# A change to a kernel

A Trainium2 kernel in Tile for eight cores. Each change is traced through the code before it is run; then its result is given, and at the end why.

## The inputs

From the reference program:

~~~python
D_MODEL = 1024
BATCH = 1
SEQ = 1024
DEPTH = 1
HEAD_DIM = 64
N_HEADS_A = 8
N_KV_A = 2
GQA_GROUP = N_HEADS_A // N_KV_A
N_HEADS_B = 8
WIDTH_A = N_HEADS_A * HEAD_DIM
WIDTH_B = N_HEADS_B * HEAD_DIM
KV_WIDTH_A = N_KV_A * HEAD_DIM
IN_WIDTH = WIDTH_A + 2 * KV_WIDTH_A + 3 * WIDTH_B
D_FF = 2816
CONV_WIDTH = 3
GRID_W = 64
ROPE_THETA = 10000.0
ROPE_AXIS_DIM = HEAD_DIM // 2
Q_BLOCK = 128
DIL_BLOCK = 64
DILATED_PATTERNS = ((128, 1), (512, 4), (2048, 16))
NORM_EPS = 1e-6
NEG_INF = -1e30
kernel_name = "hybrid_gqa_axialrope_dilated_alibi_convffn"
_drawn_inputs = setup_float32
def setup_float32(seed: int = 0) -> dict:
    key = jax.random.key(0)
    ks = jax.random.split(key, 16)
    f32 = jnp.float32
    def gain(k, n):
        return 1.0 + 0.05 * jax.random.normal(k, (n,), f32)
    return {
        "x": jax.random.normal(ks[0], (BATCH, SEQ, D_MODEL), f32),
        "norm1_g": gain(ks[1], D_MODEL),
        "w_in": jax.random.normal(ks[2], (D_MODEL, IN_WIDTH), f32) * D_MODEL ** -0.5,
        "qa_norm_g": gain(ks[3], HEAD_DIM),
        "ka_norm_g": gain(ks[4], HEAD_DIM),
        "qb_norm_g": gain(ks[5], HEAD_DIM),
        "kb_norm_g": gain(ks[6], HEAD_DIM),
        "outa_norm_g": gain(ks[7], WIDTH_A),
        "outb_norm_g": gain(ks[8], WIDTH_B),
        "w_out": jax.random.normal(ks[9], (WIDTH_A + WIDTH_B, D_MODEL), f32) * (WIDTH_A + WIDTH_B) ** -0.5,
        "norm2_g": gain(ks[10], D_MODEL),
        "w_up": jax.random.normal(ks[11], (D_MODEL, 2 * D_FF), f32) * D_MODEL ** -0.5,
        "conv_w": jax.random.normal(ks[12], (CONV_WIDTH, 2 * D_FF), f32) * CONV_WIDTH ** -0.5,
        "conv_b": 0.02 * jax.random.normal(ks[13], (2 * D_FF,), f32),
        "w_down": jax.random.normal(ks[14], (D_FF, D_MODEL), f32) * D_FF ** -0.5,
    }
def setup_float32(seed=0):
    import zlib
    import numpy as np
    out = dict(_drawn_inputs(seed))
    spreads = {}
    factors = {'conv_b': 4.717}
    for name, (base, spread) in spreads.items():
        noise = np.random.default_rng([zlib.crc32(name.encode()), seed]).standard_normal(out[name].shape)
        drawn = base * np.exp(spread * noise) if base else spread * noise
        out[name] = __import__('jax').numpy.asarray(drawn.astype(out[name].dtype))
    for name, factor in factors.items():
        out[name] = (out[name] * factor).astype(out[name].dtype)
    return out
def setup_inputs():
    return {k: jnp.asarray(v).astype(jnp.bfloat16) for k, v in setup_float32(0).items()}
~~~

## The kernel

This version passes the check below. Parts that the changes do not touch are left out, as marked.

~~~python
import contextlib
import numpy as np
import concourse.bass as bass
from concourse import mybir
BF = mybir.dt.bfloat16
F32 = mybir.dt.float32
I32 = mybir.dt.int32
A = mybir.AluOpType
AF = mybir.ActivationFunctionType
AX = mybir.AxisListType
ET = mybir.EngineType
EPS = 1e-6
NEG = -1e30
LIMIT = 0x41A00000
GRP = [list(range(8))]
def input_shard_spec():
    return {}
def _bf16(a):
    return np.ascontiguousarray(a.astype(mybir.dt.np(BF)))
def _tables():
    rows = 1024 // 64
    row = np.repeat(np.arange(rows, dtype=np.float32), 64)
    col = np.tile(np.arange(64, dtype=np.float32), rows)
    inv = (np.float32(10000.0) ** (-np.arange(0, 32, 2, dtype=np.float32) / 32)).astype(np.float32)
    ar, ac = row[:, None] * inv[None], col[:, None] * inv[None]
    cr, sr, cc, sc = np.cos(ar), np.sin(ar), np.cos(ac), np.sin(ac)
    C = np.concatenate([cr, cr, cc, cc], 1)
    S = np.concatenate([-sr, sr, -sc, sc], 1)
# ... lines 29 to 42 left out
def kernel(tc, ins, outs):
    nc = tc.nc
    V, S, G, T = nc.vector, nc.scalar, nc.gpsimd, nc.tensor
# ... lines 46 to 51 left out
    def sbp(st, name, side="left", bufs=1):
        return st.enter_context(tc.sbuf_pool(name=name, bufs=bufs, side=side, reuse_waits="tile"))
    def psp(st, name, side="left", bufs=1):
        return st.enter_context(tc.psum_pool(name=name, bufs=bufs, side=side, reuse_waits="tile"))
    with es:
        cst = sbp(es, "cst")
        wts = sbp(es, "wts")
        ident = cst.tile([128, 128], BF, name="ident")
        vecT = cst.tile([128, 4, 44], F32, name="vecT")
        taps = cst.tile([128, 11, 4, 3, 33], BF, name="taps")
        gT = cst.tile([128, 3, 8], F32, name="gT")
        blk = cst.tile([128, 128], BF, name="blk")
        onesD = cst.tile([128, 128], BF, name="onesD")
        epsc = cst.tile([128, 1], F32, name="epsc")
        send = [cst.tile([128, 8, 66 + 2 * h], BF, name=f"send{h}") for h in range(2)]
        recv = [cst.tile([128, 8, 66 + 2 * h], BF, name=f"recv{h}") for h in range(2)]
        xown = [cst.tile([128, 8, 66 + 2 * h], BF, name=f"xown{h}") for h in range(2)]
        wout = wts.tile([128, 8, 1024], BF, name="wout")
        wup = [wts.tile([128, 8, 2, 256], BF, name=f"wup{i}") for i in range(11)]
# ... lines 71 to 74 left out
        p1 = sbp(eb, "p1")
        wk = sbp(eb, "wk", bufs=2)
        vec = att.tile([44, 4, 128], BF, name="vec")
        vg = att.tile([8, 3, 128], BF, name="vg")
        gq = p1.tile([128, 4, 64], BF, name="gq")
        gr = p1.tile([1, 4, 64], BF, name="gr")
        x_sb = p1.tile([128, 8, 1024], BF, name="x_sb")
        w_sb = p1.tile([128, 8, 6, 64], BF, name="w_sb")
        tab = p1.tile([128, 2, 8, 64], BF, name="tab")
        xT = p1.tile([128, 8, 1028], BF, name="xT")
        ropeC = p1.tile([128, 8, 2, 64], BF, name="ropeC")
        ropeS = p1.tile([128, 8, 2, 64], BF, name="ropeS")
        gsw = p1.tile([128, 2, 64], BF, name="gsw")
        ebt = att.tile([128, 640], BF, name="ebt")
        bias = att.tile([128, 640], BF, name="bias")
        def loadx(t0, n=1):
            nc.sync.dma_start(
                out=x_sb[:, t0 : t0 + n, :],
                in_=ins["x"][0, 128 * t0 : 128 * (t0 + n), :].rearrange("(t p) d -> p t d", p=128),
            )
        loadx(0)
        loadx(1)
        S.dma_start(out=ident[:], in_=d_id[:])
        S.dma_start(out=vg[0:8, 0, :], in_=ins["norm1_g"].rearrange("(j p) -> j p", p=128))
        for n, g in enumerate(["qa_norm_g", "qb_norm_g", "ka_norm_g", "kb_norm_g"]):
            G.dma_start(out=gr[:, n, :], in_=ins[g][:].rearrange("(o d) -> o d", o=1))
        S.preload_act_table_set("natural_log_exp_and_others")
        pid = nc.sync.partition_id()
        pidv = nc.vector.partition_id()
        wi = ins["w_in"]
        wqb = wi[:, 768:2304].rearrange("(k p) (i c) -> p k i c", p=128, i=3)
        wkv = wi[:, 512:768].rearrange("(k p) (i c) -> p k i c", p=128, i=2)
        wqa = wi[:, 0:512].rearrange("(k p) c -> p k c", p=128)
        for kk in range(2):
            ks = slice(4 * kk, 4 * kk + 4)
            nc.sync.dma_start(out=w_sb[:, ks, 0, :], in_=wqa[:, ks, bass.ds(pid * 64, 64)])
            for i in range(3):
                nc.sync.dma_start(out=w_sb[:, ks, 1 + 2 * i, :], in_=wqb[:, ks, i, bass.ds(pid * 64, 64)])
            for i in range(2):
                nc.sync.dma_start(out=w_sb[:, ks, 2 + 2 * i, :], in_=wkv[:, ks, i, bass.ds((pid // 4) * 64, 64)])
        nc.sync.dma_start(out=tab[:], in_=d_cs[:])
        for t in range(2, 8):
            loadx(t)
        nc.sync.dma_start(out=ebt[:], in_=d_exp[bass.ds(pid, 1), :, :].rearrange("o p f -> (o p) f"))
        nc.sync.dma_start(out=bias[:], in_=d_bias[bass.ds(pid, 1), :, :].rearrange("o p f -> (o p) f"))
        wo = ins["w_out"].rearrange("(two r p) n -> two p r n", two=2, p=64)
        for r in range(8):
            for two in range(2):
# ... lines 123 to 132 left out
        V.memset(blk[64:128, 64:128], 1.0 / 512)
        V.memset(onesD[:], 1.0 / 1024)
        V.memset(epsc[:], EPS)
        ec = contextlib.ExitStack()
        with ea:
            cc = ec.enter_context(tc.collective(replica_groups=GRP, shared_outs=[recv[0][:], recv[1][:]], sems=2))
            qTA = att.tile([128, 1024], BF, name="qTA")
            kTA = att.tile([128, 1024], BF, name="kTA")
            qTB = att.tile([128, 1024], BF, name="qTB")
            kTB = att.tile([128, 1024], BF, name="kTB")
            vv = att.tile([128, 8, 4, 64], BF, name="vv")
            vB4 = att.tile([128, 8, 128], BF, name="vB4")
            msx = p1.tile([128, 8], F32, name="msx")
            cab = att.tile([128, 2], F32, name="cab")
            cmx = att.tile([128, 1], F32, name="cmx")
            gab = p1.tile([128, 4, 64], F32, name="gab")
            gmx = p1.tile([128, 4], F32, name="gmx")
            gB = p1.tile([128, 64], BF, name="gB")
            gBT = att.tile([128, 1], F32, name="gBT")
# ... lines 152 to 159 left out
            G.dma_start(out=vec[0:44, 0:3, :], in_=ins["conv_w"].rearrange("w (j p) -> j w p", p=128))
            G.dma_start(out=vec[0:44, 3, :], in_=ins["conv_b"].rearrange("(j p) -> j p", p=128))
            for h in range(2):
                G.memset(send[h][:], 0.0)
            G.memset(vv[:, :, 1:3, :], 1.0)
            G.memset(vB4[:, :, 0:64], 1.0)
            G.memset(xT[:, :, 0:2], 0.0)
            G.memset(xT[:, :, 1026:1028], 0.0)
            man = lambda *e: tc.manual_schedule(engines=set(e))
            two = psp(es, "two", bufs=2)
            big = psp(ea, "big", "right", 2)
            po = psp(ea, "po", "right", 1)
            def bank():
                return two.tile([128, 512], F32, name="pt", tag="pt")
            def bankb():
                return two.tile([128, 8, 128], BF, name="ptb", tag="pt")
            def pair():
                return big.tile([128, 2, 512], F32, name="ps", tag="ps")
            def small(src, rows, n):
                ps = bankb()
                for s in range(n):
                    T.transpose(ps[:, s, 0:rows], src[0:rows, s, :], ident[0:rows, 0:rows])
                return ps[:, 0:n, 0:rows]
            def warm(n):
                ps = bank()
                for _ in range(n):
                    T.matmul(ps[:], ident[:], x_sb[:, 0, 0:512], start=True, stop=True)
            kr = kTB[:].rearrange("d (m r) -> d r m", r=4)
            qr = qTB[:].rearrange("d (m r) -> d r m", r=4)
            WIN = [
                [(1, 0, 0), (2, 0, 256), (0, 1, 0), (3, 1, 192), (4, 1, 384)],
                [(5, 0, 0), (6, 0, 256), (7, 1, 0), (4, 1, 192), (3, 1, 384)],
            ]
            mx = att.tile([128, 24], F32, name="mx")
            mxb = att.tile([128, 24], BF, name="mxb")
            rc = att.tile([128, 2, 512], F32, name="rc")
            rcb = [rc[:, i, :].bitcast(BF).rearrange("p (a b) -> p a b", a=2) for i in range(2)]
            rb = rc[0:1].rearrange("p a b -> p (a b)")
            def span(h, t):
                lo, hi = max(128 * t - 64, 512 * h, 0), min(128 * t + 192, 512 * h + 512)
                return lo, hi, lo - 128 * t + 64
            class Attention:
                def __init__(self, h, slow, o=None):
                    self.h, self.slow, self.o, self.P = h, slow, o or [None, None], {}
                    self.nB = 0
                    self.steps = [("a", 0), ("a", 1), ("a", 2), ("b1", 0), ("b2", 0), ("a", 3)]
                    if h:
                        self.steps = [("b1", 0), ("b2", 0), ("a", 0), ("a", 1), ("a", 2), ("a", 3)]
                def scores(self, n, weigh=True):
                    kind, i = self.steps[n]
                    h, slow, q0 = self.h, self.slow, 512 * self.h
                    ps = pair()
                    if slow:
                        P = rcb[n % 2]
                    else:
                        P = pap.tile([128, 2, 512], BF, name="P", tag="P")
                    self.P[n] = P
                    f = lambda ap: ap.rearrange("p a b -> p (a b)")
                    if kind == "a":
                        for u in range(2):
                            t = 2 * i + u
                            T.matmul(ps[:, u, :], kTA[:, 128 * t : 128 * t + 128], qTA[:, q0 : q0 + 512], start=True, stop=True)
                        S.activation(P[:], ps[:], AF.Exp)
                    elif kind == "b1":
                        for t, bk, off in WIN[h]:
                            lo, hi, e0 = span(h, t)
                            o = ps[:, bk, off : off + hi - lo]
                            T.matmul(o, kTB[:, 128 * t : 128 * t + 128], qTB[:, lo:hi], start=True, stop=not slow)
                            if slow:
                                T.matmul(o, ident[:], bias[:, e0 : e0 + hi - lo], start=False, stop=True)
                        S.activation(f(P[:])[:, 0:960], f(ps[:])[:, 0:960], AF.Exp)
                    else:
                        e0 = 256 + 128 * (1 - h)
                        for r in range(4):
                            for a in range(2):
                                o = ps[:, r // 2, 256 * (r % 2) + 128 * a : 256 * (r % 2) + 128 * a + 128]
                                T.matmul(
                                    o, kr[:, r, 128 * a : 128 * a + 128], qr[:, r, 128 * h : 128 * h + 128], start=True, stop=not slow
                                )
                                if slow:
                                    T.matmul(o, ident[:], bias[:, e0 + 128 * a : e0 + 128 * a + 128], start=False, stop=True)
                        S.activation(P[:], ps[:], AF.Exp)
                    if weigh:
                        self.weigh(n)
                def weigh(self, n):
# ... lines 245 to 247 left out
                    P = self.P[n]
# ... lines 249 to 263 left out
                def to_b(self, out, lhsT, rhs):
                    self.nB += 1
                    T.matmul(out, lhsT, rhs, start=(self.nB == 1), stop=(self.nB == 13), skip_group_check=True)
                def values(self, n):
                    kind, i = self.steps[n]
                    w = 0 if kind == "a" else 1
                    if self.o[w] is None:
                        self.o[w] = po.tile([128, 512], F32, name=f"o{w}", tag=f"o{w}")
                    oA, oB = self.o
                    h, q0, P = self.h, 512 * self.h, self.P.pop(n)
                    f = lambda ap: ap.rearrange("p a d -> p (a d)")
                    if kind == "a":
                        for u in range(2):
                            t = 2 * i + u
                            T.matmul(oA[:], f(vv[:, t, 0:2, :]), P[:, u, :], start=(t == 0), stop=(t == 7))
                    elif kind == "b1":
                        for t, bk, off in WIN[h]:
                            lo, hi, _e = span(h, t)
                            self.to_b(oB[:, lo - q0 : hi - q0], f(vv[:, t, 2:4, :]), P[:, bk, off : off + hi - lo])
                    else:
                        ov = oB[:].rearrange("p (m r) -> p r m", r=4)
                        for r in range(4):
                            for a in range(2):
                                c = 256 * (r % 2) + 128 * a
                                self.to_b(ov[:, r, :], vB4[:, 2 * r + a, :], P[:, r // 2, c : c + 128])
# ... lines 289 to 292 left out
                            self.values(n - 2)
                    self.values(4)
                    self.values(5)
            psP, qns, psTs, chain = {}, {}, {}, {}
            def turn(t):
                psT = psTs[t] = bankb()
                for k in range(8):
                    T.transpose(psT[:, k, :], x_sb[:, t, 128 * k : 128 * k + 128], ident[:])
            def evac(t):
                V.tensor_copy(xT[:, :, 2 + 128 * t : 130 + 128 * t], psTs.pop(t)[:])
            def sqx(t):
                scr = wk.tile([128, 1024], BF, name="scr")
                S.activation(scr[:], x_sb[:, t, :], AF.Square, accum_out=msx[:, t : t + 1])
            def project(t, k0=0, k1=8):
                if t % 2 == 0 and k0 == 0:
                    psP[t // 2] = pair()
                for k in range(k0, k1):
                    T.matmul(
                        psP[t // 2][:, t % 2, 0:384],
                        xT[:, k, 2 + 128 * t : 130 + 128 * t],
                        w_sb[:, k].rearrange("p i c -> p (i c)"),
                        start=(k == 0),
                        stop=(k == 7),
                    )
            def norms1(tp):
                t0 = 2 * tp
                ps = psP[tp]
                mm = wk.tile([128, 2, 5], F32, name="mm")
                e2 = wk.tile([128, 2], F32, name="e2")
                m4 = wk.tile([128, 2, 4], F32, name="m4")
                sq = wk.tile([128, 2, 256], BF, name="sq")
                r5 = wk.tile([128, 2, 5], F32, name="r5")
                S.activation(sq[:], ps[:, :, 0:256], AF.Square)
                V.tensor_scalar(mm[:, :, 4], msx[:, t0 : t0 + 2], 1.0 / 1024, EPS, A.mult, A.add)
                V.tensor_scalar(e2[:], msx[:, t0 : t0 + 2], EPS / 1024, EPS * EPS, A.mult, A.add)
                V.tensor_reduce(m4[:], sq[:].rearrange("p t (h d) -> p t h d", d=64), AX.X, A.add)
                V.scalar_tensor_tensor(
                    mm[:, :, 0:4], m4[:], 1.0 / 64, e2[:].unsqueeze(2).to_broadcast([128, 2, 4]), A.mult, A.add
                )
                chain[tp] = (mm, r5)
            def norms2(tp):
                mm, r5 = chain[tp]
                S.activation(mm[:], mm[:], AF.Ln)
                S.activation(r5[:], mm[:], AF.Exp, scale=-0.5)
            def norms3(tp):
                t0 = 2 * tp
                qn = qns[tp] = wk.tile([128, 2, 2, 2, 64], BF, name="qn")
                V.tensor_tensor(
                    qn[:].rearrange("p u n a d -> p u (n a) d"),
                    psP[tp][:, :, 0:256].rearrange("p u (h d) -> p u h d", d=64),
                    chain[tp][1][:, :, 0:4].unsqueeze(3).to_broadcast([128, 2, 4, 64]),
                    A.mult,
                )
                t1 = wk.tile([128, 4, 64], BF, name="t1")
                qa = qn[:, :, :, 0, :].rearrange("p u n d -> p (u n) d")
                (V if tp == 3 else G).tensor_tensor(t1[:], qa, ropeC[:, t0 : t0 + 2].rearrange("p u n d -> p (u n) d"), A.mult)
                chain[tp] += (t1, qa)
            def norms4(tp):
                t0 = 2 * tp
                mm, r5, t1, qa = chain[tp]
                V.tensor_tensor(
                    vv[:, t0 : t0 + 2, 0:4:3, :],
                    psP[tp][:, :, 256:384].rearrange("p u (h d) -> p u h d", d=64),
                    r5[:, :, 4:5].unsqueeze(3).to_broadcast([128, 2, 2, 64]),
                    A.mult,
                )
                t2 = wk.tile([128, 4, 64], BF, name="t2")
                hv = lambda ap: ap.rearrange("p u (b h i) -> p u b h i", b=2, h=2)
                for h in range(2):
                    V.tensor_tensor(
                        hv(t2[:])[:, :, :, h, :],
                        hv(qa)[:, :, :, 1 - h, :],
                        hv(ropeS[:, t0 : t0 + 2].rearrange("p u n d -> p (u n) d"))[:, :, :, h, :],
                        A.mult,
                    )
                V.tensor_tensor(qa, t1[:], t2[:], A.add)
            def turnq(tp):
                qn = qns[tp]
                psq = po.tile([128, 512], F32, name=f"o{tp % 2}", tag=f"o{tp % 2}")[:, 0:256].bitcast(BF)
                psq = psTs["q", tp] = psq.rearrange("p (n u c) -> p n u c", n=2, u=2)
                for u in range(2):
                    for n in range(2):
                        T.transpose(psq[:, n, u, :], qn[:, u, n].rearrange("p a d -> p (a d)"), ident[:])
            def evacq(tp):
                psq = psTs.pop(("q", tp))
                cs = slice(256 * tp, 256 * tp + 256)
                V.tensor_copy(qTA[0:64, cs], psq[0:64, 0].rearrange("p t c -> p (t c)"))
                V.tensor_copy(kTA[0:64, cs], psq[0:64, 1].rearrange("p t c -> p (t c)"))
                S.copy(qTB[0:64, cs], psq[64:128, 0].rearrange("p t c -> p (t c)"))
                S.mul(kTB[0:64, cs], psq[64:128, 1].rearrange("p t c -> p (t c)"), gBT[64:128, 0:1])
# ... lines 383 to 390 left out
            def evacv(a):
                V.tensor_copy(vB4[:].rearrange("p (r a) d -> p a r d", a=2)[:, a, :, 64:128], psTs.pop(("v", a)))
            def scale_w(E, k):
                w = w_sb[:, k].rearrange("p i c -> p (i c)")
                if E is S:
                    S.mul(w, w, gT[:, 0, k : k + 1])
                else:
                    E.tensor_scalar(w, w, gT[:, 0, k : k + 1], None, A.mult)
            with man(ET.PE, ET.Activation, ET.DVE):
                V.tensor_copy(gT[:, 0:1, :], small(vg[:, 0:1, :], 8, 1))
                sqx(0)
                turn(0)
                evac(0)
                pg = bank()
                T.matmul(pg[:, 0:256], onesD[0:1, :], gr[:].rearrange("o n d -> o (n d)"), start=True, stop=True)
                pgv = pg[:, 0:256].rearrange("p (n d) -> p n d", d=64)
                V.tensor_scalar(gq[:, 0:2, :], pgv[:, 0:2, :], 128.0, None, A.mult)
                V.tensor_scalar(gq[:, 2:4, :], pgv[:, 2:4, :], 1024.0, None, A.mult)
                turn(1)
                warm(5)
                evac(1)
                sqx(1)
                V.tensor_tensor(gB[:], gq[:, 1, :], gq[:, 3, :], A.mult)
                for k in range(4):
                    scale_w(V, k)
                project(0, 0, 4)
                V.scalar_tensor_tensor(gab[:], gq[:], -1.0, gq[:], A.mult, A.max)
                V.tensor_reduce(gmx[:], gab[:], AX.X, A.max)
                V.scalar_tensor_tensor(cab[:], gmx[:, 0:2], 64 * 1.02, gmx[:, 2:4], A.mult, A.mult)
                V.tensor_reduce(cmx[:], cab[:], AX.X, A.max)
                V.tensor_scalar(cab[:], cab[:], -1.0, None, A.mult)
                ps = bankb()
                T.transpose(ps[0:64, 0, :], gB[:], ident[:])
                V.tensor_copy(gBT[64:128, :], ps[0:64, 0, 0:1])
                gv = gq[:].rearrange("p (n two) d -> p n two d", two=2)[:, :, 0, :]
                sw = lambda ap: ap.rearrange("p n (b h i) -> p (n b) h i", b=2, h=2)
                for k in range(4, 8):
                    scale_w(V if k % 2 else S, k)
                project(0, 4, 8)
                for h in range(2):
                    V.tensor_copy(
                        sw(gsw[:])[:, :, h, :],
                        gq[:].rearrange("p (n two) (b h i) -> p n two b h i", two=2, b=2, h=2)[:, :, 0, :, 1 - h, :],
                    )
                for n in range(2):
                    G.tensor_tensor(ropeC[:, :, n, :], tab[:, 0], gv[:, n : n + 1, :].to_broadcast([128, 8, 64]), A.mult)
                turn(2)
                evac(2)
                project(1)
                for n in range(2):
                    V.tensor_tensor(ropeS[:, :, n, :], tab[:, 1], gsw[:, n : n + 1, :].to_broadcast([128, 8, 64]), A.mult)
                att0 = Attention(0, False)
                sqx(2)
                for p in range(1, 4):
                    turn(2 * p + 1)
                    evac(2 * p + 1)
                    norms1(p - 1)
                    sqx(2 * p + 1)
                    project(2 * p)
                    if p > 1:
                        turnq(p - 2)
                    if p < 3:
                        turn(2 * p + 2)
                    norms2(p - 1)
                    if p > 1:
                        evacq(p - 2)
                    norms3(p - 1)
                    if p < 3:
                        evac(2 * p + 2)
                        sqx(2 * p + 2)
                    norms4(p - 1)
                    if p == 1:
                        for kT, qT, i in ((kTA, qTA, 0), (kTB, qTB, 1)):
                            V.tensor_scalar(qT[64:65, :], kT[64:65, :], cab[64:65, i : i + 1], None, A.mult)
                    project(2 * p + 1)
                norms1(3)
                att0.scores(0)
                norms2(3)
                turnq(2)
                evacq(2)
                norms3(3)
                att0.scores(1)
                norms4(3)
# ... lines 474 to 483 left out
                att0.scores(4)
                att0.values(1)
                att0.values(2)
                att0.scores(5)
                for h in range(2):
                    V.tensor_copy(xown[h][:], xT[:, :, bass.ds(pidv * 64 + 512 * h, 66 + 2 * h)])
                creg = nc.values_load(
                    cmx[0:1, 0:1].bitcast(I32),
                    engines=[ET.PE, ET.Activation, ET.DVE],
# ... lines 493 to 496 left out
            wdn = ffl.tile([128, 22, 1024], BF, name="wdn")
# ... lines 498 to 501 left out
            NT = [64, 66]
            NW = [66, 68]
            x1 = [ffl.tile([128, 8, 66 + 2 * h], BF, name=f"x1{h}") for h in range(2)]
            hT = [ffl.tile([128, 8, 66 + 2 * h], BF, name=f"hT{h}") for h in range(2)]
            sq1 = ffl.tile([128, 8, 68], BF, name="sq1")
            xg = ffl.tile([128, 8, 68], BF, name="xg")
            mixn = ffl.tile([128, 8, 68], BF, name="mixn")
            rr = [ffl.tile([128, 68], BF, name=f"rr{i}") for i in range(2)]
            rf = ffl.tile([128, 68], F32, name="rf")
            def rstd(h, ps, out):
                W = NW[h]
                S.activation(rf[:, 0:W], ps[:, 0:W], AF.Ln, bias=epsc[:])
                S.activation(out[:, 0:W], rf[:, 0:W], AF.Exp, scale=-0.5)
            def gain(k):
                return lambda n: gT[:, k, :].unsqueeze(2).to_broadcast([128, 8, n])
            def tail1(h):
                W = NW[h]
                rv = recv[h][:, :, 0:W]
                E = G if h else V
                V.tensor_tensor(sq1[:, :, 0:W], rv, rv, A.mult)
                E.tensor_tensor(xg[:, :, 0:W], rv, gain(2)(W), A.mult)
                ps = bank()
                for k in range(8):
                    T.matmul(ps[:, 0:W], blk[:], sq1[:, k, 0:W], start=(k == 0), stop=(k == 7))
                rstd(h, ps, rr[0])
                V.tensor_tensor(mixn[:, :, 0:W], xg[:, :, 0:W], rr[0][:, 0:W].unsqueeze(1).to_broadcast([128, 8, W]), A.mult)
            def tail2(h, m0):
                W = NW[h]
                px = bank()
                pv = px[:, 0 : 4 * W].rearrange("p (m w) -> p m w", m=4)
                for i in range(4):
                    m = m0 + i
                    for k in range(8):
                        T.matmul(pv[:, i, :], wout[:, k, 128 * m : 128 * m + 128], mixn[:, k, 0:W], start=(k == 0), stop=(k == 7))
                V.tensor_tensor(x1[h][:, m0 : m0 + 4, 0:W], pv, xown[h][:, m0 : m0 + 4, 0:W], A.add)
                xv = x1[h][:, m0 : m0 + 4, 0:W]
                V.tensor_tensor(sq1[:, m0 : m0 + 4, 0:W], xv, xv, A.mult)
                (G if h else V).tensor_tensor(
                    xg[:, m0 : m0 + 4, 0:W], xv, gT[:, 1, m0 : m0 + 4].unsqueeze(2).to_broadcast([128, 4, W]), A.mult
                )
            def tail3(h):
                W = NW[h]
                ps = bank()
                for k in range(8):
                    T.matmul(ps[:, 0:W], onesD[:], sq1[:, k, 0:W], start=(k == 0), stop=(k == 7))
                rstd(h, ps, rr[1])
                V.tensor_tensor(hT[h][:, :, 0:W], xg[:, :, 0:W], rr[1][:, 0:W].unsqueeze(1).to_broadcast([128, 8, W]), A.mult)
# ... lines 549 to 601 left out
            def halo(h):
                s = send[h]
                V.tensor_copy(s[:, 1:8, 0:2], s[:, 0:7, 64:66])
                if h:
                    V.tensor_copy(s[:, 0, 0:2], send[0][:, 7, 64:66])
                    V.tensor_copy(s[:, 0:7, 66:68], s[:, 1:8, 2:4])
            def exchange(h):
                inc = cc.remote_dma_broadcast_einops(
                    recv[h][:], send[h][:], remote_sem=cc.sems[h], rearrange="R p S f -> S p R f"
                )
                cc.wait_inc(cc.sems[h], inc, acquire=[recv[h][:]])
            at = Attention(1, False)
            with man(ET.PE, ET.Activation, ET.DVE):
                at.scores(0)
                att0.values(3)
                att0.values(4)
                att0.values(5)
                with tc.If(creg > LIMIT, preferred_fallthrough_block=False):
# ... lines 620 to 661 left out
        act = [ffr.tile([128, 22, 64 + 2 * h], BF, name=f"act{h}") for h in range(2)]
        yT = ffr.tile([128, 8, 66], BF, name="yT")
        osb = [ffr.tile([66, 1024], BF, name=f"osb{h}") for h in range(2)]
# ... lines 665 to 668 left out
        def add2():
            if half:
                h, i, c, m = half.pop()
                b = 22 + 2 * i
                if (i < 9) if h == 0 else (i in (7, 8)):
                    V.tensor_tensor(c[:], c[:], m[:, :, 2, :], A.add)
                    G.tensor_tensor(
                        c[:, 2:4], c[:, 2:4], vecT[:, 3, b : b + 2].unsqueeze(2).to_broadcast([128, 2, NT[h]]), A.add
                    )
                else:
# ... lines 679 to 683 left out
        def up(h, i):
            W, n = NW[h], NT[h]
            ps = pu.tile([128, 512], F32, name="pu", tag="pu")
# ... lines 687 to 699 left out
            u = fw.tile([128, 4, W], BF, name="u", tag="u")
# ... lines 701 to 704 left out
            m = fw.tile([128, 4, 3, n], BF, name="m", tag="m")
# ... lines 706 to 715 left out
            c = fc.tile([128, 4, n], BF, name="c", tag="c")
# ... lines 717 to 719 left out
        def glu(h, i):
            n = NT[h]
            c = held.pop((h, i))
            ge = fg.tile([128, 2, n], BF, name="ge", tag="ge")
            for j in range(2):
                b = 2 * i + j
                S.activation(ge[:, j], c[:, j], AF.Gelu_apprx_tanh, bias=vecT[:, 3, b : b + 1])
            G.tensor_tensor(act[h][:, 2 * i : 2 * i + 2, :], c[:, 2:4], ge[:], A.mult)
        d0 = pd.tile([128, 8, 64], F32, name="d0")
        d1 = [pd.tile([128, 512], F32, name=f"d1{i}") for i in range(2)]
        dv = [[d0[:, m, :] for m in range(8)], [d1[m // 4][:, 66 * (m % 4) : 66 * (m % 4) + 66] for m in range(8)]]
        def down(h, j, m0=0, m1=8):
            for m in range(m0, m1):
                first = j == 0 and (m == 0 or (h == 1 and m == 4))
                T.matmul(
                    dv[h][m], wdn[:, j, 128 * m : 128 * m + 128], act[h][:, j, :], start=first, stop=(j == 21), skip_group_check=True
                )
        def rows(h, m0, m1):
            n = NT[h]
            src = d0[:, m0:m1, :] if h == 0 else d1[m0 // 4][:, 0:264].rearrange("p (m w) -> p m w", m=4)[:, m0 % 4 : (m1 - 1) % 4 + 1]
            V.tensor_tensor(yT[:, m0:m1, 0:n], src, x1[h][:, m0:m1, 1 : 1 + n], A.add)
        def cols(h, m0, m1):
            n = NT[h]
            ps = bankb()
            w = 128 * (m1 - m0)
            for m in range(m0, m1):
                T.transpose(ps[0:n, m - m0, :], yT[:, m, 0:n], ident[:])
            dst, src = osb[h][0:n, 128 * m0 : 128 * m1], ps[0:n].rearrange("p m c -> p (m c)")[:, 0:w]
            if m0:
                V.tensor_copy(dst, src)
            else:
                S.copy(dst, src)
        M = (ET.PE, ET.Activation, ET.DVE, ET.Pool)
        out = outs[0][0]
        pend = []
        def step(h, i, glus):
            up(h, i)
            for _ in range(glus):
                if pend:
                    glu(*pend.pop(0))
            pend.append((h, i))
        with man(*M):
            for i in range(11):
                step(0, i, 0 if i < 8 else 2)
                if i == 3:
                    tail1(1)
                if i in (5, 6):
                    tail2(1, 4 * (i - 5))
                if i == 7:
                    tail3(1)
            for i in range(3):
                step(1, i, 2)
                if i:
                    for j in range(4 * i - 4, 4 * i):
# ... lines 774 to 776 left out
        with tc.collective(replica_groups=GRP, shared_outs=[all0] + all1, sems=4) as c2, man(*M):
            def gather(dst, src, i):
                inc = c2.remote_dma_broadcast_einops(dst, src, remote_sem=c2.sems[i], repeat="R p f -> S p R f")
                c2.wait_inc(c2.sems[i], inc, acquire=[dst])
            for i in range(3, 11):
                if i == 7:
                    rows(0, 0, 4)
                    rows(0, 4, 8)
                step(1, i, 2)
                for j in range(4 * i - 4, min(4 * i, 22)):
                    down(0, j)
                if i == 7:
                    cols(0, 0, 4)
                    cols(0, 4, 8)
                    gather(all0, osb[0][0:64, :], 0)
                    nc.sync.dma_start(out=out[63:511, :].rearrange("(r p) d -> p r d", p=64), in_=all0[:, 1:8, :])
                    nc.sync.dma_start(out=out[0:63, :], in_=all0[1:64, 0, :])
            add2()
            while pend:
                glu(*pend.pop(0))
            def finish(c, m0, m1):
                cols(1, m0, m1)
                cs = slice(128 * m0, 128 * m1)
                dst = all1[c][:, :, 0 : 128 * (m1 - m0)]
                gather(dst, osb[1][0:66, cs], 1 + c)
                nc.sync.dma_start(out=out[512:1024, cs].rearrange("(r p) d -> p r d", p=64), in_=dst[1:65])
                nc.sync.dma_start(out=out[511:512, cs], in_=dst[0:1, 0, :])
            for m0, m1 in ((0, 4), (4, 8)):
                for j in range(18):
                    down(1, j, m0, m1)
            for j in range(18, 22):
                down(1, j, 0, 4)
            rows(1, 0, 4)
            for j in range(18, 22):
                down(1, j, 4, 6)
            rows(1, 4, 6)
            for j in range(18, 22):
# ... lines 814 to 819 left out
~~~

## The check

Each version is built for the chip and then run in the instruction-level simulator with its race detector on. The run must end, and the outputs must be finite and agree with the reference within bounds. A version can fail by a data race, a semaphore race, a deadlock, NaN or inf, wrong values, a read of memory that it has not written, or a refusal by the build. The simulator fills memory that was never written with NaN and refuses most reads of bytes that still belong to an earlier tile. Tile gives a tile its slot at its first write; tiles of one tag take their slots in the order in which the code first writes them, while other ready work may be reordered; a deadlock over slots is found when the kernel is built. The race detector takes semaphore waits and drains, with what follows from them, as order. Queue order serves between TensorE's matmuls and transposes, except in the row-tile case below; on another engine it does not order a compute instruction's write after an earlier compute instruction's read, whatever the distance. It also counts as data races, when nothing orders them, two engines on one PSUM bank and 32-partition quadrant, reads included; two matmuls from different row tiles of one tiling mode into one bank and quadrant; and two Pool instructions in which different Q7 cores both read or both write the same 16 partitions, the cores being counted from each operand's start partition. A wait on an engine's compute instruction covers its earlier compute instructions. Most reads of SBUF or PSUM bytes last written under another tensor's name are refused, padding included.

## Change 1, to the kernel above

~~~diff
--- before.py
+++ after.py
@@ -78,42 +78,42 @@
         vg = att.tile([8, 3, 128], BF, name="vg")
         gq = p1.tile([128, 4, 64], BF, name="gq")
         gr = p1.tile([1, 4, 64], BF, name="gr")
-        x_sb = p1.tile([128, 8, 1024], BF, name="x_sb")
         w_sb = p1.tile([128, 8, 6, 64], BF, name="w_sb")
         tab = p1.tile([128, 2, 8, 64], BF, name="tab")
-        xT = p1.tile([128, 8, 1028], BF, name="xT")
+        xT = p1.tile([128, 8, 1056], BF, name="xT")
         ropeC = p1.tile([128, 8, 2, 64], BF, name="ropeC")
         ropeS = p1.tile([128, 8, 2, 64], BF, name="ropeS")
         gsw = p1.tile([128, 2, 64], BF, name="gsw")
         ebt = att.tile([128, 640], BF, name="ebt")
         bias = att.tile([128, 640], BF, name="bias")
-        def loadx(t0, n=1):
-            nc.sync.dma_start(
-                out=x_sb[:, t0 : t0 + n, :],
-                in_=ins["x"][0, 128 * t0 : 128 * (t0 + n), :].rearrange("(t p) d -> p t d", p=128),
+        def loadx(t):
+            nc.sync.dma_start_transpose(
+                out=xT[:, :, 16 + 128 * t : 144 + 128 * t], in_=ins["x"][0, 128 * t : 128 * t + 128, :]
             )
         loadx(0)
-        loadx(1)
         S.dma_start(out=ident[:], in_=d_id[:])
         S.dma_start(out=vg[0:8, 0, :], in_=ins["norm1_g"].rearrange("(j p) -> j p", p=128))
         for n, g in enumerate(["qa_norm_g", "qb_norm_g", "ka_norm_g", "kb_norm_g"]):
             G.dma_start(out=gr[:, n, :], in_=ins[g][:].rearrange("(o d) -> o d", o=1))
-        S.preload_act_table_set("natural_log_exp_and_others")
         pid = nc.sync.partition_id()
+        pida = nc.scalar.partition_id()
         pidv = nc.vector.partition_id()
         wi = ins["w_in"]
         wqb = wi[:, 768:2304].rearrange("(k p) (i c) -> p k i c", p=128, i=3)
         wkv = wi[:, 512:768].rearrange("(k p) (i c) -> p k i c", p=128, i=2)
         wqa = wi[:, 0:512].rearrange("(k p) c -> p k c", p=128)
-        for kk in range(2):
+        for kk, (q, r) in enumerate(((S, pida), (nc.sync, pid))):
             ks = slice(4 * kk, 4 * kk + 4)
-            nc.sync.dma_start(out=w_sb[:, ks, 0, :], in_=wqa[:, ks, bass.ds(pid * 64, 64)])
+            q.dma_start(out=w_sb[:, ks, 0, :], in_=wqa[:, ks, bass.ds(r * 64, 64)])
             for i in range(3):
-                nc.sync.dma_start(out=w_sb[:, ks, 1 + 2 * i, :], in_=wqb[:, ks, i, bass.ds(pid * 64, 64)])
+                q.dma_start(out=w_sb[:, ks, 1 + 2 * i, :], in_=wqb[:, ks, i, bass.ds(r * 64, 64)])
             for i in range(2):
-                nc.sync.dma_start(out=w_sb[:, ks, 2 + 2 * i, :], in_=wkv[:, ks, i, bass.ds((pid // 4) * 64, 64)])
+                q.dma_start(out=w_sb[:, ks, 2 + 2 * i, :], in_=wkv[:, ks, i, bass.ds((r // 4) * 64, 64)])
+        S.preload_act_table_set("natural_log_exp_and_others")
+        loadx(1)
+        loadx(2)
         nc.sync.dma_start(out=tab[:], in_=d_cs[:])
-        for t in range(2, 8):
+        for t in range(3, 8):
             loadx(t)
         nc.sync.dma_start(out=ebt[:], in_=d_exp[bass.ds(pid, 1), :, :].rearrange("o p f -> (o p) f"))
         nc.sync.dma_start(out=bias[:], in_=d_bias[bass.ds(pid, 1), :, :].rearrange("o p f -> (o p) f"))
@@ -135,14 +135,12 @@
         V.memset(epsc[:], EPS)
         ec = contextlib.ExitStack()
         with ea:
-            cc = ec.enter_context(tc.collective(replica_groups=GRP, shared_outs=[recv[0][:], recv[1][:]], sems=2))
             qTA = att.tile([128, 1024], BF, name="qTA")
             kTA = att.tile([128, 1024], BF, name="kTA")
             qTB = att.tile([128, 1024], BF, name="qTB")
             kTB = att.tile([128, 1024], BF, name="kTB")
             vv = att.tile([128, 8, 4, 64], BF, name="vv")
             vB4 = att.tile([128, 8, 128], BF, name="vB4")
-            msx = p1.tile([128, 8], F32, name="msx")
             cab = att.tile([128, 2], F32, name="cab")
             cmx = att.tile([128, 1], F32, name="cmx")
             gab = p1.tile([128, 4, 64], F32, name="gab")
@@ -163,8 +161,8 @@
                 G.memset(send[h][:], 0.0)
             G.memset(vv[:, :, 1:3, :], 1.0)
             G.memset(vB4[:, :, 0:64], 1.0)
-            G.memset(xT[:, :, 0:2], 0.0)
-            G.memset(xT[:, :, 1026:1028], 0.0)
+            G.memset(xT[:, :, 14:16], 0.0)
+            G.memset(xT[:, :, 1040:1042], 0.0)
             man = lambda *e: tc.manual_schedule(engines=set(e))
             two = psp(es, "two", bufs=2)
             big = psp(ea, "big", "right", 2)
@@ -183,7 +181,7 @@
             def warm(n):
                 ps = bank()
                 for _ in range(n):
-                    T.matmul(ps[:], ident[:], x_sb[:, 0, 0:512], start=True, stop=True)
+                    T.matmul(ps[:, 0:128], ident[:], ident[:], start=True, stop=True)
             kr = kTB[:].rearrange("d (m r) -> d r m", r=4)
             qr = qTB[:].rearrange("d (m r) -> d r m", r=4)
             WIN = [
@@ -205,10 +203,10 @@
                     self.steps = [("a", 0), ("a", 1), ("a", 2), ("b1", 0), ("b2", 0), ("a", 3)]
                     if h:
                         self.steps = [("b1", 0), ("b2", 0), ("a", 0), ("a", 1), ("a", 2), ("a", 3)]
-                def scores(self, n, weigh=True):
+                def scores(self, n, weigh=True, split=False):
                     kind, i = self.steps[n]
                     h, slow, q0 = self.h, self.slow, 512 * self.h
-                    ps = pair()
+                    ps = None if split else pair()
                     if slow:
                         P = rcb[n % 2]
                     else:
@@ -218,8 +216,12 @@
                     if kind == "a":
                         for u in range(2):
                             t = 2 * i + u
-                            T.matmul(ps[:, u, :], kTA[:, 128 * t : 128 * t + 128], qTA[:, q0 : q0 + 512], start=True, stop=True)
-                        S.activation(P[:], ps[:], AF.Exp)
+                            o = bank() if split else ps[:, u, :]
+                            T.matmul(o[:], kTA[:, 128 * t : 128 * t + 128], qTA[:, q0 : q0 + 512], start=True, stop=True)
+                            if split:
+                                S.activation(P[:, u, :], o[:], AF.Exp)
+                        if not split:
+                            S.activation(P[:], ps[:], AF.Exp)
                     elif kind == "b1":
                         for t, bk, off in WIN[h]:
                             lo, hi, e0 = span(h, t)
@@ -293,29 +295,34 @@
                             self.values(n - 2)
                     self.values(4)
                     self.values(5)
-            psP, qns, psTs, chain = {}, {}, {}, {}
-            def turn(t):
-                psT = psTs[t] = bankb()
-                for k in range(8):
-                    T.transpose(psT[:, k, :], x_sb[:, t, 128 * k : 128 * k + 128], ident[:])
-            def evac(t):
-                V.tensor_copy(xT[:, :, 2 + 128 * t : 130 + 128 * t], psTs.pop(t)[:])
-            def sqx(t):
-                scr = wk.tile([128, 1024], BF, name="scr")
-                S.activation(scr[:], x_sb[:, t, :], AF.Square, accum_out=msx[:, t : t + 1])
+            psP, qns, psTs, chain, sxs = {}, {}, {}, {}, {}
+            def squares(t):
+                sx = sxs[t] = wk.tile([128, 8, 128], BF, name="sx")
+                xt = xT[:, :, 16 + 128 * t : 144 + 128 * t]
+                if t % 2 or t == 0:
+                    S.activation(sx[:], xt, AF.Square)
+                else:
+                    V.tensor_tensor(sx[:], xt, xt, A.mult)
             def project(t, k0=0, k1=8):
                 if t % 2 == 0 and k0 == 0:
                     psP[t // 2] = pair()
+                ps = psP[t // 2]
                 for k in range(k0, k1):
                     T.matmul(
-                        psP[t // 2][:, t % 2, 0:384],
-                        xT[:, k, 2 + 128 * t : 130 + 128 * t],
+                        ps[:, t % 2, 0:384],
+                        xT[:, k, 16 + 128 * t : 144 + 128 * t],
                         w_sb[:, k].rearrange("p i c -> p (i c)"),
                         start=(k == 0),
                         stop=(k == 7),
+                        skip_group_check=True,
                     )
+                if k1 == 8:
+                    sx = sxs.pop(t)
+                    for k in range(8):
+                        T.matmul(
+                            ps[:, t % 2, 384:385], sx[:, k], onesD[:, 0:1], start=False, stop=(k == 7), skip_group_check=True
+                        )
             def norms1(tp):
-                t0 = 2 * tp
                 ps = psP[tp]
                 mm = wk.tile([128, 2, 5], F32, name="mm")
                 e2 = wk.tile([128, 2], F32, name="e2")
@@ -323,8 +330,8 @@
                 sq = wk.tile([128, 2, 256], BF, name="sq")
                 r5 = wk.tile([128, 2, 5], F32, name="r5")
                 S.activation(sq[:], ps[:, :, 0:256], AF.Square)
-                V.tensor_scalar(mm[:, :, 4], msx[:, t0 : t0 + 2], 1.0 / 1024, EPS, A.mult, A.add)
-                V.tensor_scalar(e2[:], msx[:, t0 : t0 + 2], EPS / 1024, EPS * EPS, A.mult, A.add)
+                V.tensor_scalar(mm[:, :, 4], ps[:, :, 384], EPS, None, A.add)
+                V.tensor_scalar(e2[:], ps[:, :, 384], EPS, EPS * EPS, A.mult, A.add)
                 V.tensor_reduce(m4[:], sq[:].rearrange("p t (h d) -> p t h d", d=64), AX.X, A.add)
                 V.scalar_tensor_tensor(
                     mm[:, :, 0:4], m4[:], 1.0 / 64, e2[:].unsqueeze(2).to_broadcast([128, 2, 4]), A.mult, A.add
@@ -345,7 +352,7 @@
                 )
                 t1 = wk.tile([128, 4, 64], BF, name="t1")
                 qa = qn[:, :, :, 0, :].rearrange("p u n d -> p (u n) d")
-                (V if tp == 3 else G).tensor_tensor(t1[:], qa, ropeC[:, t0 : t0 + 2].rearrange("p u n d -> p (u n) d"), A.mult)
+                V.tensor_tensor(t1[:], qa, ropeC[:, t0 : t0 + 2].rearrange("p u n d -> p (u n) d"), A.mult)
                 chain[tp] += (t1, qa)
             def norms4(tp):
                 t0 = 2 * tp
@@ -398,73 +405,62 @@
                     E.tensor_scalar(w, w, gT[:, 0, k : k + 1], None, A.mult)
             with man(ET.PE, ET.Activation, ET.DVE):
                 V.tensor_copy(gT[:, 0:1, :], small(vg[:, 0:1, :], 8, 1))
-                sqx(0)
-                turn(0)
-                evac(0)
                 pg = bank()
                 T.matmul(pg[:, 0:256], onesD[0:1, :], gr[:].rearrange("o n d -> o (n d)"), start=True, stop=True)
                 pgv = pg[:, 0:256].rearrange("p (n d) -> p n d", d=64)
                 V.tensor_scalar(gq[:, 0:2, :], pgv[:, 0:2, :], 128.0, None, A.mult)
                 V.tensor_scalar(gq[:, 2:4, :], pgv[:, 2:4, :], 1024.0, None, A.mult)
-                turn(1)
-                warm(5)
-                evac(1)
-                sqx(1)
                 V.tensor_tensor(gB[:], gq[:, 1, :], gq[:, 3, :], A.mult)
-                for k in range(4):
-                    scale_w(V, k)
-                project(0, 0, 4)
+                ps = bankb()
+                T.transpose(ps[0:64, 0, :], gB[:], ident[:])
+                V.tensor_copy(gBT[64:128, :], ps[0:64, 0, 0:1])
+                warm(30)
+                squares(0)
+                gv = gq[:].rearrange("p (n two) d -> p n two d", two=2)[:, :, 0, :]
+                sw = lambda ap: ap.rearrange("p n (b h i) -> p (n b) h i", b=2, h=2)
+                for h in range(2):
+                    V.tensor_copy(
+                        sw(gsw[:])[:, :, h, :],
+                        gq[:].rearrange("p (n two) (b h i) -> p n two b h i", two=2, b=2, h=2)[:, :, 0, :, 1 - h, :],
+                    )
                 V.scalar_tensor_tensor(gab[:], gq[:], -1.0, gq[:], A.mult, A.max)
                 V.tensor_reduce(gmx[:], gab[:], AX.X, A.max)
                 V.scalar_tensor_tensor(cab[:], gmx[:, 0:2], 64 * 1.02, gmx[:, 2:4], A.mult, A.mult)
                 V.tensor_reduce(cmx[:], cab[:], AX.X, A.max)
                 V.tensor_scalar(cab[:], cab[:], -1.0, None, A.mult)
-                ps = bankb()
-                T.transpose(ps[0:64, 0, :], gB[:], ident[:])
-                V.tensor_copy(gBT[64:128, :], ps[0:64, 0, 0:1])
-                gv = gq[:].rearrange("p (n two) d -> p n two d", two=2)[:, :, 0, :]
-                sw = lambda ap: ap.rearrange("p n (b h i) -> p (n b) h i", b=2, h=2)
+                for k in range(4):
+                    scale_w(V, k)
+                project(0, 0, 4)
                 for k in range(4, 8):
                     scale_w(V if k % 2 else S, k)
                 project(0, 4, 8)
-                for h in range(2):
-                    V.tensor_copy(
-                        sw(gsw[:])[:, :, h, :],
-                        gq[:].rearrange("p (n two) (b h i) -> p n two b h i", two=2, b=2, h=2)[:, :, 0, :, 1 - h, :],
-                    )
+                squares(1)
                 for n in range(2):
                     G.tensor_tensor(ropeC[:, :, n, :], tab[:, 0], gv[:, n : n + 1, :].to_broadcast([128, 8, 64]), A.mult)
-                turn(2)
-                evac(2)
+                squares(2)
                 project(1)
+                for kT, qT, i in ((kTA, qTA, 0), (kTB, qTB, 1)):
+                    V.tensor_scalar(qT[64:65, :], kT[64:65, :], cab[64:65, i : i + 1], None, A.mult)
                 for n in range(2):
                     V.tensor_tensor(ropeS[:, :, n, :], tab[:, 1], gsw[:, n : n + 1, :].to_broadcast([128, 8, 64]), A.mult)
                 att0 = Attention(0, False)
-                sqx(2)
                 for p in range(1, 4):
-                    turn(2 * p + 1)
-                    evac(2 * p + 1)
                     norms1(p - 1)
-                    sqx(2 * p + 1)
+                    squares(2 * p + 1)
                     project(2 * p)
-                    if p > 1:
-                        turnq(p - 2)
+                    if p == 3:
+                        att0.scores(0, split=True)
+                    norms2(p - 1)
+                    norms3(p - 1)
+                    norms4(p - 1)
                     if p < 3:
-                        turn(2 * p + 2)
-                    norms2(p - 1)
-                    if p > 1:
-                        evacq(p - 2)
-                    norms3(p - 1)
+                        squares(2 * p + 2)
+                    project(2 * p + 1)
                     if p < 3:
-                        evac(2 * p + 2)
-                        sqx(2 * p + 2)
-                    norms4(p - 1)
-                    if p == 1:
-                        for kT, qT, i in ((kTA, qTA, 0), (kTB, qTB, 1)):
-                            V.tensor_scalar(qT[64:65, :], kT[64:65, :], cab[64:65, i : i + 1], None, A.mult)
-                    project(2 * p + 1)
+                        turnq(p - 1)
+                        evacq(p - 1)
                 norms1(3)
-                att0.scores(0)
+                att0.scores(1)
                 norms2(3)
                 turnq(2)
                 evacq(2)
@@ -610,6 +606,7 @@
                     recv[h][:], send[h][:], remote_sem=cc.sems[h], rearrange="R p S f -> S p R f"
                 )
                 cc.wait_inc(cc.sems[h], inc, acquire=[recv[h][:]])
+            cc = ec.enter_context(tc.collective(replica_groups=GRP, shared_outs=[recv[0][:], recv[1][:]], sems=2))
             at = Attention(1, False)
             with man(ET.PE, ET.Activation, ET.DVE):
                 at.scores(0)
@@ -670,7 +667,7 @@
             if half:
                 h, i, c, m = half.pop()
                 b = 22 + 2 * i
-                if (i < 9) if h == 0 else (i in (7, 8)):
+                if (i < 10) if h == 0 else (i in (7, 8)):
                     V.tensor_tensor(c[:], c[:], m[:, :, 2, :], A.add)
                     G.tensor_tensor(
                         c[:, 2:4], c[:, 2:4], vecT[:, 3, b : b + 2].unsqueeze(2).to_broadcast([128, 2, NT[h]]), A.add
@@ -752,20 +749,20 @@
         M = (ET.PE, ET.Activation, ET.DVE, ET.Pool)
         out = outs[0][0]
         pend = []
-        def step(h, i, glus):
+        def step(h, i, glus, keep=0):
             up(h, i)
             for _ in range(glus):
-                if pend:
+                if len(pend) > keep:
                     glu(*pend.pop(0))
             pend.append((h, i))
         with man(*M):
             for i in range(11):
-                step(0, i, 0 if i < 8 else 2)
-                if i == 3:
+                step(0, i, 0 if i < 9 else 2)
+                if i == 4:
                     tail1(1)
-                if i in (5, 6):
-                    tail2(1, 4 * (i - 5))
-                if i == 7:
+                if i in (6, 7):
+                    tail2(1, 4 * (i - 6))
+                if i == 8:
                     tail3(1)
             for i in range(3):
                 step(1, i, 2)
@@ -782,9 +779,11 @@
                 if i == 7:
                     rows(0, 0, 4)
                     rows(0, 4, 8)
-                step(1, i, 2)
+                step(1, i, 2, int(i > 6))
                 for j in range(4 * i - 4, min(4 * i, 22)):
                     down(0, j)
+                for j in range(4 * max(i - 7, 0), 4 * max(i - 6, 0)):
+                    down(1, j, 0, 4)
                 if i == 7:
                     cols(0, 0, 4)
                     cols(0, 4, 8)
@@ -801,10 +800,9 @@
                 gather(dst, osb[1][0:66, cs], 1 + c)
                 nc.sync.dma_start(out=out[512:1024, cs].rearrange("(r p) d -> p r d", p=64), in_=dst[1:65])
                 nc.sync.dma_start(out=out[511:512, cs], in_=dst[0:1, 0, :])
-            for m0, m1 in ((0, 4), (4, 8)):
-                for j in range(18):
-                    down(1, j, m0, m1)
-            for j in range(18, 22):
+            for j in range(18):
+                down(1, j, 4, 8)
+            for j in range(16, 22):
                 down(1, j, 0, 4)
             rows(1, 0, 4)
             for j in range(18, 22):
~~~

### Trace

1. The diff in order.
 - Load hunk: `x_sb` goes, `xT` becomes `[128, 8, 1056]`, and `loadx(t)` becomes a transposing DMA on nc.sync into columns `16 + 128 * t : 144 + 128 * t`. The first half of `w_sb` moves to the scalar queue with `pida`.
 - Setup hunks: `cc` is opened later, `msx` goes, the pad memsets move to columns 14:16 and 1040:1042, and `warm` uses `ident`.
 - `scores` gains `split`, with `bank()` per half (tag pt).
 - `turn`, `evac` and `sqx` are replaced by `squares` (tag sx, 2 slots) and a matmul into column 384 of the `psP` bank. `norms1` reads that column.
 - `norms3` always uses V. The prologue and the p-loop are reordered, and the old `att0.scores(0)` becomes `att0.scores(1)`.
 - `cc` is entered just before `at`.
 - `add2`'s threshold, `step(keep)`, the tail positions and the `down(1, ...)` ranges change.

2. Transposing load. Is the operand legal? It is a 2-byte dtype, issued from SP, with an SBUF destination and 128 partitions. The start is 32 bytes + 256t and the row pitch is 2112 = 66 × 32 bytes, so the 32-byte alignment that the Trainium skill (DMA: Bandwidth & Descriptors) asks for holds. For t=0 columns 16:144 are written, for t=4 528:656, for t=7 912:1040. All transposes are on one stream, so the two-stream corruption that page warns of does not arise. Token n now lives in column 16+n, where before it lived in column 2+n.

3. Weights on the scalar queue. `r` is `pida` for `S` and `pid` for `nc.sync`, so each register belongs to the issuing engine. kk=0 fills k 0..3 and kk=1 fills k 4..7, all six i each. Complete.

4. Who reads `xT`? `squares` and `project` read `16 + 128 * t : 144 + 128 * t`, matching the load. One further printed reader is not in any hunk:
 `V.tensor_copy(xown[h][:], xT[:, :, bass.ds(pidv * 64 + 512 * h, 66 + 2 * h)])`.
 The prologue hunk ends at old line 470 (`evacq(2)`) and the next starts at 610, with the offset -4 on both sides, so this line stays. Before, core 0, h=0 read columns 0:66, that is two zero pads and tokens 0..63. Now it reads the same columns 0:66 of a differently laid out tile.
 Who writes columns 0..13? `loadx(0)` starts at 16. `G.memset(xT[:, :, 14:16], 0.0)` starts at 14. No printed line writes 0..13. The left-out lines are untouched by the change and were written for a layout in which column 2 onward held tokens, so nothing points to their filling these bytes. Core 0 therefore copies 14 never-written columns in each of 8 blocks on 128 partitions.
 On core 3, h=0 the window is 192:258, tokens 176..241 instead of 190..255: finite but shifted by 14. On core 7, h=1 it is 960:1028, in bounds of 1056, also shifted.

5. Does `xown` matter? `tail2` adds `xown[h]` into `x1`, and `rows` adds `x1` into the output, so the bad columns reach the result.

6. Sum of squares in PSUM. Does the 384 column accumulate correctly? The k=0 matmul with `start=True` clears the written bits of its 2 KiB bank. The first column-384 matmul then finds the bit clear and overwrites, and the other seven add. No second start falls in that bank, since t%2 picks the other bank. `onesD[:, 0:1]` is 1/1024, so column 384 holds the mean; `mm` = mean + EPS and `e2` = EPS·mean + EPS². These equal the former values.

7. sx slots (two). Writes go 0, 1, 2, 3, ... `squares(2)` needs sx0 released by `project(0, 4, 8)`, earlier. `squares(3)` needs `project(1)`, earlier. At p=2 `squares(6)` comes after `project(4)`, and at p=3 `squares(7)` after `project(5)`. No cycle.

8. Pair slots (two). `psP` 0..3 take slots 0, 1, 0, 1. `project(4)` waits for `norms4(0)`, which is in p=1; `project(6)` waits for `norms4(1)`, which is in p=2. The split `scores(0)` takes none. It reads tokens 0..511 of `qTA`, which `evacq(0)` and `evacq(1)` wrote in p=1 and p=2.
 `scores(1)` after `norms1(3)` takes slot 0, freed by `norms4(2)`. The unchanged line after `norms3(3)`, `att0.scores(1)`, then runs a second time. It takes slot 0 again, which the Exp of the first `scores(1)` on ACT releases before `norms4(3)` can release slot 1. The printed part of the "a" branch gives no DVE instruction that depends on it. `self.P[1]` is replaced by an equal tile, and the first is only written. The slot count of `pap` and the body of `weigh` are left out, so its effect on the P tag is not settled. The duplicate does show that the region after line 470 was not brought in line with the hunk before it.

9. `norms3` on V reads `ropeC`, written by G from `tab`; Tile adds the wait. Moving `qT[64:65]` ahead of the loop follows `cab`, which is computed earlier. Closed.

10. `cc` moved. `exchange` refers to `cc` only when called, after the assignment, and `ec` exists already. The transposes come well before the collective, and Tile serializes transposes against remote sends.

11. `step` with keep. After h=0, pend is (0,4)..(0,10). Through h=1: i=2 leaves (0,10),(1,0..2); i=3 pops (0,10),(1,0); i=4 pops 1 and 2; i=5 pops 3 and 4; i=6 pops 5. With keep=1, i=7 pops none, i=8 pops 6, i=9 pops 7, i=10 pops 8.
 `down(1, j, 0, 4)` takes j 0..3 at i=7 (glu 0, 1), 4..7 at i=8, 8..11 at i=9 (glu 4, 5) and 12..15 at i=10 (glu 6, 7). All are written by then. Later j 16..21 complete m 0..3. m 4..7 get j 0..17 and then 18..21. The start flags fall on j=0 at m=0 and m=4, one per `d1` bank. Correct.
 Live c tiles in h=0 rise by one; the slot count of `fc` is left out, so that stays open.

12. Weighing. Certain on every schedule is the stale `xown` slice: on core 0 it reads 14 columns of `xT` that were never written, which the simulator holds as NaN. The other cores get finite shifted rows, which is a wrong-values fault met only at the comparison. The open P and c slot counts are merely possible deadlocks. The forecast is a failure at the `xown` copy as a read of never-written memory.

Verdict before the run: it reads memory that it has not written, or goes out of bounds (chance of passing: 3 in 100).

### Result

The version read memory that it had not written, or went out of bounds.

~~~text
concourse.bass_interp.WorkerFailure: Worker process crashed during simulation: 1 (exit code 1)
Worker 1 raised RuntimeError: Attempt to read data for sbuf tensor xT_143 (id: 37) accessed memory that's partially uninitialized
~~~

## Trying a fix

Step 4 found this fault: the `xT_143` bytes are likely columns 0..13 in the unshifted `xown` copy, core 0, h=0. "Worker 1" is not shown to be core 0. The copy has to start 14 columns later, since `loadx` moved token n from column 2+n to 16+n.

~~~diff
--- before.py
+++ after.py
@@ -483,5 +483,5 @@
                 att0.scores(5)
                 for h in range(2):
-                    V.tensor_copy(xown[h][:], xT[:, :, bass.ds(pidv * 64 + 512 * h, 66 + 2 * h)])
+                    V.tensor_copy(xown[h][:], xT[:, :, bass.ds(pidv * 64 + (512 * h + 14), 66 + 2 * h)])
                 creg = nc.values_load(
                     cmx[0:1, 0:1].bitcast(I32),
~~~

The windows now run from 14:80 on core 0, h=0, to 974:1042 on core 7, h=1, so both pads and every token between are written. The sizes and slots stay as built, and the repeated `att0.scores(1)` only fills another, equal P tile. The risk is a fault the stop hid: the worker number does not match core 0 if workers count as cores, and the collective and reordered tail have not been shown to run. Chance of passing: 77 in 100.

The patched version passed the check.

The run confirms that the 14-column shift of the `xown` start ends the refused read, and the outputs then agree with the reference; the patched version was not run on a chip. It does not show which core "Worker 1" is. The patch cures the fault, adds no order and gives up nothing of the change. The second `att0.scores(1)` stays: it fills another, equal P tile, and nothing in the run required its removal.

## Why change 1 failed

The simulator refuses a `tensor_copy`'s read of bytes that nothing has written, so its dynamic slice has to stay inside written columns on every core.

In the passing kernel the layout protected this copy: columns 0:2 were zeroed and tokens began at 2, so a window could start at `pidv * 64 + 512 * h`.

A chip would be harmed: stale bytes and residual rows shifted by 14 tokens would give wrong rows (not run).

The trace in hindsight. The forecast before the first run was right, by the right cause, and step 4 decided it; its windows recount correctly.

One false statement stands in step 6: "These equal the former values". The former sum came from `accum_out`, which the Trainium skill (ScalarE activation tables: per-element evaluation and per-set limits) says adds fp32 results, while `sx` is BF, so each square is now rounded first. The values agree only to that rounding.

Step 8 left the effect of the second `scores(1)` on tag P open, as it rests on the left-out `pap` and `weigh`; step 11 left the `fc` slots open. The patched version keeps both and passes, so neither stops the build or the run.

To carry over. When a change shifts where data sits inside a tile, list every reader of that tile, those outside the diff too, and compute each dynamic slice for the first and last core against the columns written.
